# A change to a kernel

A Trainium2 kernel in Tile. Each change is traced through the code before it is run; then its result is given, and at the end why.

## The inputs

From the reference program:

~~~python
D_MODEL = 4096
BATCH = 1
SEQ = 256
DEPTH = 1
N_META = 16
ATTN_HEADS = 16
HEAD_DIM = 128
D_ATTN = ATTN_HEADS * HEAD_DIM
D_CONV = D_MODEL - D_ATTN
CONV_GROUPS = 16
CONV_WIDTH = 3
D_MIX = D_ATTN + D_CONV
D_IN = 4 * D_ATTN + 4 * D_CONV
Q_BLOCK = 128
EPS = 1e-6
kernel_name = "hymba_stickbreak_shortconv_hybrid"
_drawn_inputs = setup_inputs
def setup_inputs(seed: int = 0) -> dict:
    key = jax.random.key(seed)
    ks = jax.random.split(key, 10)
    f32 = jnp.float32
    x = jax.random.normal(ks[0], (BATCH, SEQ, D_MODEL), f32)
    meta_tokens = jax.random.normal(ks[1], (N_META, D_MODEL), f32)
    norm_g = 1.0 + 0.01 * jax.random.normal(ks[2], (DEPTH, D_MODEL), f32)
    w_in = jax.random.normal(ks[3], (DEPTH, D_MODEL, D_IN), f32) * (D_MODEL ** -0.5)
    conv_w = jax.random.normal(ks[4], (DEPTH, CONV_WIDTH, D_CONV), f32) * (CONV_WIDTH ** -0.5)
    attn_norm_g = 1.0 + 0.01 * jax.random.normal(ks[5], (DEPTH, D_ATTN), f32)
    conv_norm_g = 1.0 + 0.01 * jax.random.normal(ks[6], (DEPTH, D_CONV), f32)
    w_out = jax.random.normal(ks[7], (DEPTH, D_MIX, D_MODEL), f32) * (D_MIX ** -0.5)
    final_norm_g = 1.0 + 0.01 * jax.random.normal(ks[8], (D_MODEL,), f32)
    return {"x": x, "meta_tokens": meta_tokens, "norm_g": norm_g, "w_in": w_in,
            "conv_w": conv_w, "attn_norm_g": attn_norm_g, "conv_norm_g": conv_norm_g,
            "w_out": w_out, "final_norm_g": final_norm_g}
def setup_inputs(seed=0):
    import zlib
    import numpy as np
    out = dict(_drawn_inputs(seed))
    spreads = {}
    factors = {'norm_g': 4.176, 'attn_norm_g': 8.0, 'conv_norm_g': 8.0, 'final_norm_g': 5.659}
    for name, (base, spread) in spreads.items():
        noise = np.random.default_rng([zlib.crc32(name.encode()), seed]).standard_normal(out[name].shape)
        drawn = base * np.exp(spread * noise) if base else spread * noise
        out[name] = __import__('jax').numpy.asarray(drawn.astype(out[name].dtype))
    for name, factor in factors.items():
        out[name] = (out[name] * factor).astype(out[name].dtype)
    return out
~~~

## The kernel

This version passes the check below. Parts that the changes do not touch are left out, as marked.

~~~python
import math
from contextlib import ExitStack
import concourse.bass as bass
import concourse.tile as tile
from concourse import mybir
from concourse._compat import with_exitstack
F32 = mybir.dt.float32
F32R = mybir.dt.float32r
I32 = mybir.dt.int32
AF = mybir.ActivationFunctionType
ALU = mybir.AluOpType
AX = mybir.AxisListType
P = 128
D = 4096
KC = D // P
SEQ = 256
META = 16
L = SEQ + META
XROW = 320
HEADS = 16
UNITS = 32
UNITS_PER = 16
GROUPS = 8
EPS = 1e-6
ZW = 416
NEG = -1.0e30
SEED = float(0x5F1FFFF9)
NA = 2.38924456
NB = 0.703952253
RS = -0.375 * NB
WARM = 10
LOADS, SPLITS, RING = 8, 5, 6
HELD = (1, 4, 7, 10, 13)
LENT = (2, 5, 8, 11, 14, 15, 6, 3, 9)
SJ = (2, 1, 5, 4, 8, 11, 7, 14, 15, 10, 6, 13, 3, 9)
OUT_ORDER = (0, 1, 2, 3, 8, 4, 9, 5, 10, 6, 11, 7, 12, 13, 14, 15)
OUT_FIRST = (0, 1, 2, 3, 4, 5, 6, 7, 8, 9, 14, 10, 15, 11, 12, 13)
OUT_SJ = (8, 9, 10, 11, 12, 13)
MIXED = {(0, "A"): 1, (1, "B"): 2, (3, "A"): 3, (5, "B"): 4, (7, "B"): 5, (11, "A"): 6}
def hwid(g):
    return 384 if g == GROUPS + 3 else 512
def sevens(g):
    return OUT_SJ[1:4] if g == GROUPS else OUT_SJ if g > GROUPS else SJ if g else ()
def seven(g, j):
    return j in sevens(g)
def in_pieces():
    out, zone = [], []
    def pair(g, j):
        for q in "ABTU" if seven(g, j) else "AB":
            out.append((q, g, j))
    def block(u, b, kcs):
        for kc in kcs:
            out.append(("p", (u, b), kc))
    def blocks_of(g, pairs):
        return [(2 * g + u, b, kcs) for u, b in pairs for kcs in ((0, 1), (2, 3))]
    first = ((0, 0), (0, 1), (0, 2), (0, 3), (1, 0), (1, 1), (1, 2))
    last = ((1, 3),)
    for g in range(GROUPS):
        plain = [j for j in range(KC // 2) if not seven(g, j)]
        left = blocks_of(g - 1, last) if g else []
        for n, j in enumerate(plain):
            if left:
                block(*left.pop(0))
            pair(g, j)
            if g == 0 and 4 <= j < 13:
                out.append(("x", j - 4))
        zone += [("R", g)] * (len(out) - len(zone))
        todo = blocks_of(g, first)
        for j in sevens(g):
            pair(g, j)
            block(*todo.pop(0))
        for t in todo:
            block(*t)
        zone += [("S", g)] * (len(out) - len(zone))
    for i, t in enumerate(blocks_of(GROUPS - 1, last)):
        block(*t)
        if i:
            out.append(("m", 0))
    zone += [("Z", GROUPS - 1)] * (len(out) - len(zone))
    return out, zone
G0, CW0, AG0, CG0, NPAR = 0, 32, 80, 96, 112
@with_exitstack
def kernel_body(ctx, tc, xt, xin, xm, par, fg, w1, w2, out):
    nc = tc.nc
    const = ctx.enter_context(tc.tile_pool(name="const", bufs=1))
    wk = ctx.enter_context(tc.tile_pool(name="wk", bufs=1))
    wp = ctx.enter_context(tc.tile_pool(name="wp", bufs=4))
    wp.tile([P, 56], F32, name="pad_w", bufs=1)
    wk.tile([P, 32], F32, name="pad_wk")
    pp = ctx.enter_context(tc.tile_pool(name="pp", bufs=1, space=bass.MemoryType.PSUM))
    dp = ctx.enter_context(tc.tile_pool(name="dp", bufs=1, space=bass.MemoryType.DRAM))
    turn = [0]
    free = [[4, 5, 6, 7]]
    hd = {}
    def bank(nm, i=None):
        if i is None:
            i = free[0][turn[0] % len(free[0])]
            turn[0] += 1
        return pp.tile([P, 512], F32, tag=f"b{i}", name=nm)
    ones = wk.tile([P, P], F32, tag="zl0", name="ones")
    nc.vector.memset(ones, 1.0 / P)
    warm = bank("warm")
    for _ in range(WARM):
        nc.tensor.matmul(out=warm[:, :P], lhsT=ones, rhs=ones, start=True, stop=True)
    pt = const.tile([P, NPAR], F32, name="pt")
    nc.sync.dma_start(out=pt, in_=par)
    pieces, zone = in_pieces()
    ends, fin, top = {}, {}, {}
    for i, p in enumerate(pieces):
        if p[0] == "p":
            ends[p[1]] = i
        elif p[0] in "ABTU":
            top[p[1]] = i
        if p[0] == "p" and zone[i][0] == "S":
            fin[p[1][0] // 2] = i
    n1 = len(pieces)
    for g in range(GROUPS, GROUPS + 4):
        for at_, j in enumerate(OUT_ORDER if g > GROUPS else OUT_FIRST):
            for q in "ABTU" if seven(g, j) else "AB":
                pieces.append((q, g, j))
                if g == GROUPS and (at_, q) in MIXED:
                    pieces.append(("m", MIXED[at_, q]))
        fin[g] = len(pieces) - 1
    for kc in range(8):
        pieces.append(("o", 8, kc))
    n = len(pieces)
    real = [i for i, p in enumerate(pieces) if p[0] in "ABTUpo"]
    nth = {i: sum(k < i for k in real) for i in range(n)}
    where, c1, c2 = {}, 0, 0
    for i, p in enumerate(pieces):
        if p[0] in "pAB" and i < n1:
            where[i] = w1[c1]
            c1 += 1
        elif p[0] in "ABo":
            where[i] = w2[c2]
            c2 += 1
    sumd = {j: dp.tile([P, 2, 4, P], F32, name=f"sumd{j}") for j in LENT}
    mixd = [dp.tile([P, 4, SEQ], F32, name=f"mixd{g}") for g in range(GROUPS - 1)]
    ident = const.tile([P, P], F32, name="ident")
    nc.vector.memset(ident, 0.0)
    nc.gpsimd.affine_select(out=ident, in_=ident, pattern=[[-1, P]], compare_op=ALU.not_equal, fill=1.0,
                            base=0, channel_multiplier=1)
    eight = const.tile([P, META], F32, name="eight")
    nc.vector.memset(eight, 1.0)
    nc.gpsimd.affine_select(out=eight, in_=eight, pattern=[[-8, META]], compare_op=ALU.is_ge, fill=0.0,
                            base=0, channel_multiplier=1)
    nc.gpsimd.affine_select(out=eight, in_=eight, pattern=[[8, META]], compare_op=ALU.is_ge, fill=0.0,
                            base=7, channel_multiplier=-1)
    at = const.tile([P, 4 * P], F32, name="at")
    nc.vector.memset(at[:, :P], 0.0)
    a3 = const.tile([META, P], F32, name="a3")
    nc.vector.memset(a3, 0.0)
    zmask = const.tile([P, L], F32, name="zmask")
    nc.vector.memset(zmask, 0.0)
    nc.gpsimd.affine_select(out=zmask[:, L - P:], in_=zmask[:, L - P:], pattern=[[-1, P]],
                            compare_op=ALU.is_gt, fill=NEG, base=0, channel_multiplier=1)
    one = const.tile([P, 1], F32, name="one")
    nc.vector.memset(one, 1.0)
    half = const.tile([P, 1], F32, name="half")
    nc.vector.memset(half, 0.5)
    rstd = const.tile([P, L], F32, name="rstd")
    rt = const.tile([P, 2], F32, name="rt")
    rq = const.tile([P, 2], F32, name="rq")
    rt2 = const.tile([P, 2], F32, name="rt2")
    fac = const.tile([P, 8], F32, name="fac")
    sq9 = const.tile([P, 9], F32, name="sq9")
# ... lines 167 to 179 left out
    def small(nm):
        return [wk.tile([P, 8], F32, tag=f"sm{i}", name=f"{nm}{i}") for i in range(3)]
    xctx = ExitStack()
    xp = xctx.enter_context(tc.tile_pool(name="xp", bufs=1, side="right"))
    xs = [xp.tile([P, 4, 2, XROW], F32R, name=f"xs{j}") for j in range(8)]
    xp.tile([P, 40], F32, name="pad_x")
    sctx = ExitStack()
    sp = sctx.enter_context(tc.tile_pool(name="sp", bufs=1))
    S = {j: sp.tile([P, 2, 4, P], F32R, name=f"sum{j}") for j in HELD}
    xr = {}
    def load_x(j, parts=1):
        t = wk.tile([P, 2, L], F32, tag="cb0" if j % 2 else "cq", name=f"xr{j}")
        for i in range(parts):
            c = slice(2 * i // parts, 2 * (i + 1) // parts)
            nc.sync.dma_start(out=t[:, c, :], in_=xt[:, 2 * j + c.start:2 * j + c.stop, :])
        xr[j] = t
    def prep_x(j, parts=1):
        t = xr.pop(j)
        x = xs[j // 2][:, 2 * (j % 2):2 * (j % 2) + 2, :, :L]
        for i in range(2):
            g = pt[:, G0 + 2 * j + i:G0 + 2 * j + i + 1]
            if i or parts == 2:
                nc.vector.tensor_scalar(out=t[:, i, :], in0=t[:, i, :], scalar1=g, scalar2=None, op0=ALU.mult)
            else:
# ... lines 204 to 212 left out
    def lent(j):
        return sp.tile([P, 2, 4, P], F32R, tag="lent", name=f"lent{j}", bufs=2)
    def late_sums(j):
        x = xs[j // 2][:, 2 * (j % 2):2 * (j % 2) + 2, :, META:L].bitcast(F32)
        t = wk.tile([P, 2, SEQ], F32, tag="cb1", name=f"xt{j}")
        nc.vector.tensor_tensor(out=t, in0=x[:, :, 0], in1=x[:, :, 1], op=ALU.add)
        d = lent(j)
        f = raw_sums(t, j)
        yield 2
        nc.scalar.copy(out=d[:, 0], in_=f)
        yield 1
        nc.vector.tensor_tensor(out=d[:, 1], in0=f, in1=d[:, 0].bitcast(F32), op=ALU.subtract)
        yield 1
        nc.sync.dma_start(out=sumd[j], in_=d.bitcast(F32))
    def kept_sums(d, t, j):
        f = raw_sums(t, f"o{j}")
        yield 2
        nc.scalar.copy(out=d[:, 0], in_=f)
        yield 1
        nc.vector.tensor_tensor(out=d[:, 1], in0=f, in1=d[:, 0].bitcast(F32), op=ALU.subtract)
    def raw_sums(t, j):
        a11, a21 = t[:, 0, :P], t[:, 0, P:]
        a12, a22 = t[:, 1, :P], t[:, 1, P:]
        f = wk.tile([P, 4, P], F32, tag="u2", name=f"sf{j}", bufs=2)
        v = nc.gpsimd
        v.tensor_tensor(out=f[:, 0, :], in0=a21, in1=a22, op=ALU.subtract)
        v.tensor_tensor(out=f[:, 2, :], in0=a11, in1=a21, op=ALU.subtract)
        v.tensor_tensor(out=f[:, 1, :], in0=f[:, 0, :], in1=a11, op=ALU.subtract)
        v.tensor_tensor(out=f[:, 3, :], in0=a12, in1=f[:, 1, :], op=ALU.add)
        return f
    def token_sums(dst, t, j):
        f = raw_sums(t, j)
        nc.scalar.copy(out=dst[:, 0], in_=f)
        nc.vector.tensor_tensor(out=dst[:, 1], in0=f, in1=dst[:, 0].bitcast(F32), op=ALU.subtract)
    mixh, mixl = [], []
    def open_mix(g0):
        if g0 == 0:
            sctx.close()
        mixp = ctx.enter_context(tc.tile_pool(name=f"mixp{g0}", bufs=1))
        mixh.extend(mixp.tile([P, 4, SEQ], F32R, name=f"mixh{g}") for g in range(g0, g0 + 4))
        mixl.extend(mixp.tile([P, 4, SEQ], F32R, name=f"mixl{g}") for g in range(g0, g0 + 4))
    raws, splits, S2 = {}, {}, {}
    def load(i):
        p = pieces[i]
        if p[0] in "TU":
            return
        if p[:2] == ("A", 0) and p[2] > 0:
            load_x(p[2])
        if p[0] == "A" and 0 < p[1] < GROUPS and p[2] in LENT and seven(*p[1:]):
            S[p[2]] = lent(p[2])
            nc.sync.dma_start(out=S[p[2]].bitcast(F32), in_=sumd[p[2]])
        t = wp.tile([P, 1024], F32, tag="raw", name=f"raw{i}", bufs=5)
        raws[i] = t
        if p[0] == "x":
            if p[1] < 8:
                r, c = divmod(p[1], 4)
                nc.sync.dma_start(out=t, in_=xin[r * P:(r + 1) * P, c * 1024:(c + 1) * 1024])
            else:
                nc.sync.dma_start(out=t[:, :512], in_=xm)
        elif p[0] == "m":
            nc.sync.dma_start(out=t.rearrange("p (a b) -> p a b", a=4), in_=mixd[p[1]])
        elif i < 2:
            for h in range(2):
                nc.sync.dma_start(out=t[:, 512 * h:512 * h + 512], in_=where[i][:, 512 * h:512 * h + 512])
                if i == 0 and h == 0:
                    nc.sync.dma_start(out=xr[0][:, 1:, :], in_=xt[:, 1:2, :])
        else:
            w = 2 * hwid(p[1]) if p[0] in "AB" else 1024
            nc.sync.dma_start(out=t[:, :w], in_=where[i][:, :w])
    sums = {}
    def split(i):
        p = pieces[i]
        if p[:2] == ("A", 0):
            prep_x(p[2], 2 if p[2] == 0 else 1)
        parts = 2 if i < 2 else 1
        if p[0] == "x":
            t = raws.pop(i)
            w = 1024 if p[1] < 8 else 512
            nc.scalar.activation(out=t[:, :w], in_=t[:, :w], func=AF.Square, accum_out=sq9[:, p[1]:p[1] + 1])
            return
        if p[0] == "m":
            t = raws.pop(i).rearrange("p (a b) -> p a b", a=4)
            h, lo = mixh[p[1]], mixl[p[1]]
            nc.scalar.copy(out=h, in_=t)
            for q in range(2):
                j = 2 * p[1] + q
                if j in OUT_SJ:
                    if j < 12:
                        S2[j] = fgs["pool"].tile([P, 2, 4, P], F32R, tag=f"keep{j - 8}", name=f"osum{j}")
                    else:
                        S2[j] = wk.tile([P, 2, 4, P], F32R, tag="cq" if j == 12 else "cb0", name=f"osum{j}")
                    later(now[0], kept_sums, S2[j], t[:, 2 * q:2 * q + 2], j)
            return lambda: nc.vector.tensor_tensor(out=lo, in0=t, in1=h.bitcast(F32), op=ALU.subtract)
        t = sums.pop(p) if p[0] in "TU" else raws.pop(i)
        two = p[0] in "AB" and seven(p[1], p[2])
        hw = hwid(p[1]) if p[0] in "ABTU" else 512
        w = hw if two and p[0] == "B" else 2 * hw
        if n - 8 <= i < n - RING:
            h, lo = (fgs["pool"].tile([P, 1024], F32R, tag=f"keep{2 * (i - n + 8) + q}", name=f"keep{i}_{q}")
                     for q in range(2))
        else:
            h = wp.tile([P, 1024], F32R, tag="wh", name=f"wh{i}", bufs=RING)
            lo = wp.tile([P, 1024], F32R, tag="wl", name=f"wl{i}", bufs=RING)
        splits[i] = (h, lo)
        def low(c):
            nc.vector.tensor_tensor(out=lo[:, c], in0=t[:, c], in1=h[:, c].bitcast(F32), op=ALU.subtract)
        for q in range(parts):
            c = slice(q * w // parts, (q + 1) * w // parts)
            nc.scalar.copy(out=h[:, c], in_=t[:, c])
            if parts == 2:
                low(c)
        if parts == 2:
            return
        if two and p[0] == "A":
            sums[p] = t
        elif two:
            s = wp.tile([P, 1024], F32, tag="tt", name=f"t{i}", bufs=1)
            sums[("T",) + p[1:]], sums[("U",) + p[1:]] = s, t
        def rest():
            if not two or p[0] == "A":
                low(slice(0, w))
                return
            a = sums.pop(("A",) + p[1:])
            c1, c2 = slice(0, hw), slice(hw, 2 * hw)
            nc.vector.tensor_tensor(out=s[:, :2 * hw].rearrange("p (a b) -> p a b", a=2),
                                    in0=a[:, :2 * hw].rearrange("p (a b) -> p a b", a=2),
                                    in1=t[:, c2].unsqueeze(1).broadcast_to([P, 2, hw]), op=ALU.add)
            nc.vector.tensor_tensor(out=t[:, c2], in0=a[:, c2], in1=s[:, c1], op=ALU.add)
            low(c1)
            nc.vector.tensor_tensor(out=t[:, c1], in0=t[:, c1], in1=t[:, c2], op=ALU.add)
        return rest
    psum = {}
    def mm_k(ps, b, k, h, lo):
        x = xs[k // 4][:, k % 4, :, :L]
        s = 0 if b < 2 else META - 2
        o = ps[:, s:L]
        nc.tensor.matmul(out=o, lhsT=h, rhs=x[:, 0, s:], start=k == 0, stop=False)
        nc.tensor.matmul(out=o, lhsT=h, rhs=x[:, 1, s:], start=False, stop=False)
        nc.tensor.matmul(out=o, lhsT=lo, rhs=x[:, 0, s:], start=False, stop=k == KC - 1)
    def mm_p(key, j, a, h, lo):
        o = psum[key][:, :hwid(key[0])]
        last = left[key] == 1
        nc.tensor.matmul(out=o, lhsT=a[1], rhs=h, start=key not in begun, stop=False)
        begun.add(key)
        nc.tensor.matmul(out=o, lhsT=a[0], rhs=h, start=False, stop=False)
        nc.tensor.matmul(out=o, lhsT=a[0], rhs=lo, start=False, stop=last)
        left[key] -= 1
    begun, left = set(), {}
    D11, D12, D21, D22, P1, P5, P7, P6 = range(8)
    USES = {"A": (P1, D12), "B": (D11,), "T": (P5, P7), "U": (D21, P6)}
    def works(i):
        _, g, j = pieces[i]
        lo_, hi_ = slice(0, hwid(g)), slice(hwid(g), 2 * hwid(g))
        def a(t, kk):
            k = 2 * j + kk
            if g >= GROUPS:
                return [m[k // 4][:, k % 4, t * P:(t + 1) * P] for m in (mixh, mixl)]
            return [xs[k // 4][:, k % 4, q, META + t * P:META + (t + 1) * P] for q in range(2)]
        if not seven(g, j):
            return {"A": ((D11, a(0, 0), lo_), (D21, a(1, 0), lo_), (D12, a(0, 1), hi_), (D22, a(1, 1), hi_)),
                    "B": ((D11, a(0, 1), lo_), (D21, a(1, 1), lo_), (D12, a(0, 0), hi_), (D22, a(1, 0), hi_))}
        def s(q):
            t = (S2 if g >= GROUPS else S)[j]
            return [t[:, 0, q - 1], t[:, 1, q - 1]]
        return {"A": ((P1, a(0, 0), lo_), (D12, s(4), hi_)), "B": ((D11, a(0, 1), lo_),),
                "T": ((P5, s(1), lo_), (P7, s(3), hi_)), "U": ((D21, a(1, 1), lo_), (P6, s(2), hi_))}
    for q, g, j in (p for p in pieces if p[0] in "ABTU"):
        for o in USES[q] if seven(g, j) else (D11, D21, D12, D22):
            left[g, o] = left.get((g, o), 0) + 1
    def mm_in(i):
        p = pieces[i]
        if p[0] in "xm":
            return
        wh, wl = splits.pop(i)
        if p[0] == "p":
            _, (u, b), kc = p
            if kc == 0:
                psum[u, b, "p"] = bank(f"mm{u}_{b}", block_bank(i))
            for kk in range(8):
                c = slice(kk * P, (kk + 1) * P)
                mm_k(psum[u, b, "p"], b, kc * 8 + kk, wh[:, c], wl[:, c])
            return
        for q, st, c in works(i)[p[0]]:
            key = p[1], q
            if key not in begun:
                psum[key] = bank(f"P{q}_{p[1]}", (q + 4 * p[1]) % 8)
            mm_p(key, p[2], st, wh[:, c], wl[:, c])
    def block_bank(i):
        kind, g = zone[i]
        (u, b), d = pieces[i][1], 4 * (g % 2)
        if kind == "R":
            return 4 - d
        if kind == "Z":
            return d + 2 * ((2 * u + b) % 2)
        return d + D22 if g else (4, 5, 6, 0, 1, 2, 4)[4 * u + b]
    def spare(i):
        kind, g = zone[i] if i < n1 else ("Z", GROUPS - 1)
        d = 4 * (g % 2)
        if kind == "R":
            return [(4 - d + q) % 8 for q in (3, 1, 2)] if g else [7]
        if kind == "Z":
            return [d + 3, d + 1]
        return [d + D22] if g else [7]
    tasks, now = [], [0]
    def later(at, fn, *args):
        tasks.append((at, fn, args))
    def run_tasks(i):
        while True:
            ready = [t for t in tasks if t[0] <= i]
            if not ready:
                return
            t = min(ready, key=lambda t: t[0])
            tasks.remove(t)
            g = t[2] if t[1] is None else t[1](*t[2])
            if g is not None:
                k = next(g, None)
                if k is not None:
                    tasks.append((after(i, k), None, g))
    V, A, G, T = nc.vector, nc.scalar, nc.gpsimd, nc.tensor
    def finish_stats():
        sst = wk.tile([P, 8], F32, tag="sm3", name="sst")
# ... lines 434 to 436 left out
        rep = wk.tile([P, 3, P], F32, tag="u2", name="rep", bufs=2)
# ... lines 438 to 443 left out
        m = wk.tile([P, L], F32, tag="zm", name="xmean")
        V.tensor_scalar(out=m, in0=ss[:, :L], scalar1=1.0 / 32.0, scalar2=None, op0=ALU.mult)
        x, y, t = (wk.tile([P, L], F32, tag=q, name=f"st{q}", bufs=2 if q == "u2" else 1) for q in ("u2", "zl0", "kT1"))
# ... lines 447 to 456 left out
    def blocks(dst, src, n, i):
        d = dst.rearrange("p (c x) -> p c x", c=n)
        s = src.rearrange("p (c x) -> p c x", c=n)
        for j in range(4):
            A.copy(out=d[32 * j:32 * j + 32, :, 32 * i:32 * i + 32], in_=s[32 * i:32 * i + 32, :, 32 * j:32 * j + 32])
    cy = {}
    def k_block(u, src):
        kt = wk.tile([P, L], F32, tag=f"kT{u % 2}", name=f"kT{u}")
        V.tensor_tensor(out=kt, in0=src, in1=rstd, op=ALU.mult)
        hd[u, "k"] = kt
    def v_block(u, src, at_):
        vt = wk.tile([P, L + META], F32, tag="vt", name=f"vt{u}")
        G.memset(vt[:, L:L + META], 0.0)
        V.tensor_tensor(out=vt[:, :L], in0=src, in1=rstd, op=ALU.mult)
        def vtrans():
            y = wk.tile([P, 416], F32, tag="zs", name=f"yv{u}")
            V.transpose(out=y[:, :L + META], in_=vt[:, :L + META])
            yield 1
            vv = wk.tile([P, 2 * P], F32, tag=f"vv{u % 2}", name=f"vv{u}")
            for i in range(4):
                blocks(vv, y[:, :2 * P], 2, i)
                yield 1
            v3 = wk.tile([META, P], F32, tag=f"v3{u % 2}", name=f"v3{u}")
            for i in range(4):
                A.copy(out=v3[:, 32 * i:32 * i + 32], in_=y[32 * i:32 * i + META, 2 * P:2 * P + 32])
            hd[u, "v"] = (vv, v3)
        later(at_, vtrans)
    def c_block(u, src):
        c = wk.tile([P, SEQ + 2], F32, tag="cc", name=f"cc{u}")
        V.tensor_tensor(out=c, in0=src, in1=rstd[:, META - 2:], op=ALU.mult)
        hd[u, "c"] = c
    def h_block(u, src, at_):
        c = hd.pop((u, "c"))
        V.tensor_tensor(out=c, in0=src, in1=c, op=ALU.mult)
        def conv():
            V.tensor_tensor(out=c, in0=c, in1=rstd[:, META - 2:], op=ALU.mult)
            yield 1
            y = wk.tile([P, SEQ], F32, tag=f"cy{u % 2}", name=f"cy{u}")
            w = [pt[:, CW0 + 3 * u + i:CW0 + 3 * u + i + 1] for i in range(3)]
            A.mul(out=y, in_=c[:, 0:SEQ], mul=w[0])
            yield 1
            V.scalar_tensor_tensor(out=y, in0=c[:, 1:SEQ + 1], scalar=w[1], in1=y, op0=ALU.mult, op1=ALU.add)
            V.scalar_tensor_tensor(out=y, in0=c[:, 2:SEQ + 2], scalar=w[2], in1=y, op0=ALU.mult, op1=ALU.add)
            cy[u] = y
        later(at_, conv)
    def plain_block(u, b, e):
        ps = psum.pop((u, b, "p"))
        if b == 0:
            k_block(u, ps[:, :L])
        elif b == 1:
            v_block(u, ps[:, :L], after(e, 1))
        elif b == 2:
            c_block(u, ps[:, META - 2:L])
        else:
            h_block(u, ps[:, META - 2:L], after(e, 1))
    gr = {}
    def open_rows(g):
        cb = wk.tile([P, 2, 512], F32, tag=f"cb{g % 2}", name=f"cb{g}")
        gr[g] = dict(cb=cb)
        if g:
            A.copy(out=cb[:, 1], in_=psum.pop((g, D22)))
    def evict(g):
        s = gr[g]
        cq = s["cq"] = wk.tile([P, 2, 512], F32, tag="cq", name=f"cq{g}")
        cb = s["cb"]
        if g:
            p1, p5, p7, p6 = (psum.pop((g, q)) for q in (P1, P5, P7, P6))
            A.copy(out=cq[:, 0], in_=p1)
            V.tensor_tensor(out=cb[:, 0], in0=p6, in1=cq[:, 0], op=ALU.add)
            V.tensor_tensor(out=cq[:, 1], in0=p7, in1=cb[:, 0], op=ALU.add)
            V.tensor_tensor(out=cb[:, 1], in0=p5, in1=cb[:, 1], op=ALU.add)
            V.tensor_tensor(out=cb[:, 0], in0=p5, in1=cb[:, 0], op=ALU.subtract)
            V.tensor_tensor(out=cb[:, 1], in0=cb[:, 1], in1=cq[:, 1], op=ALU.subtract)
        for q, d in ((D11, cq[:, 0]), (D21, cq[:, 1]), (D12, cb[:, 0])):
            if g:
                V.tensor_tensor(out=d, in0=psum.pop((g, q)), in1=d, op=ALU.add)
            else:
                A.copy(out=d, in_=psum.pop((g, q)))
        if not g:
            A.copy(out=cb[:, 1], in_=psum.pop((g, D22)))
        for c, q in (("cq", "h"), ("cb", "c")):
            v = s[c].rearrange("p t (u w x) -> p t u w x", u=2, w=2)
            s[q] = v[:, :, :, 0, :], v[:, :, :, 1, :]
    def silu(g, q):
        z = gr[g][q][1]
        s = wk.tile([P, 2, 2, P], F32, tag="u2", name=f"sg{q}{g}", bufs=2)
        for t in range(2):
            A.activation(out=s[:, t], in_=z[:, t], func=AF.Sigmoid, scale=rt[:, t:t + 1])
            G.tensor_tensor(out=z[:, t], in0=z[:, t], in1=s[:, t], op=ALU.mult)
    def conv_out(g):
        bb, z = gr[g]["c"]
        for t in range(2):
            G.tensor_tensor(out=z[:, t], in0=z[:, t], in1=bb[:, t], op=ALU.mult)
            for u in range(2):
                y = cy[2 * g + u].rearrange("p (t x) -> p t x", t=2)
                G.tensor_tensor(out=z[:, t, u], in0=z[:, t, u], in1=y[:, t], op=ALU.mult)
    def squares(g, q):
        y = gr[g][q][1]
        if "ss" not in gr[g]:
            gr[g]["ss"] = wk.tile([P, 8], F32, tag="sm3", name=f"ss{g}")
        ss = gr[g]["ss"]
        j = wk.tile([P, P], F32, tag="junk", name=f"j{q}{g}")
        f = 0 if q == "h" else 4
        for t in range(2):
            for u in range(2):
                c = f + 2 * u + t
                A.activation(out=j, in_=y[:, t, u], func=AF.Square, scale=(rt if q == "h" else rt2)[:, t:t + 1],
                             accum_out=ss[:, c:c + 1])
    def norm(g):
        ss = gr[g]["ss"]
        V.tensor_scalar(out=ss, in0=ss, scalar1=1.0 / P, scalar2=None, op0=ALU.mult)
        r = rsqrt_raw(ss, 8, EPS, *small(f"n{g}_"))
        V.tensor_tensor(out=ss, in0=r, in1=fac, op=ALU.mult)
        for f, q in ((0, "h"), (4, "c")):
            yield 1
            y = gr[g][q][1]
            for t in range(2):
                for u in range(2):
                    c = f + 2 * u + t
                    A.mul(out=y[:, t, u], in_=y[:, t, u], mul=ss[:, c:c + 1])
    def mix_t(g, q, u, o):
        y = gr[g][q][1]
        for t in range(2):
            T.transpose(out=o[:, t * P:(t + 1) * P], in_=y[:, t, u], identity=ident)
    def mix_out(g, q, us, o):
        m0 = 0 if q == "h" else 2
        gc = AG0 if q == "h" else CG0
        for i, u in enumerate(us):
            p = o[:, i * SEQ:(i + 1) * SEQ]
            gn = pt[:, gc + 2 * g + u:gc + 2 * g + u + 1]
            if g < GROUPS - 1:
                m = wk.tile([P, SEQ], F32, tag="u2", name=f"mf{q}{g}_{u}", bufs=2)
                A.mul(out=m, in_=p, mul=gn)
                A.dma_start(out=mixd[g][:, m0 + u, :], in_=m)
            else:
                h, lo = mixh[g][:, m0 + u, :], mixl[g][:, m0 + u, :]
                A.mul(out=h, in_=p, mul=gn)
                V.scalar_tensor_tensor(out=lo, in0=p, scalar=gn, in1=h.bitcast(F32), op0=ALU.mult, op1=ALU.subtract)
    def q_t(g):
        q = gr[g]["h"][0]
        o = bank(f"qT{g}")
        for u in range(2):
            for t in range(2):
                c = (2 * u + t) * P
                T.transpose(out=o[:, c:c + P], in_=q[:, t, u], identity=ident)
        yield 1
        A.copy(out=q, in_=o.rearrange("p (u t x) -> p t u x", u=2, t=2))
    def scores(g):
# ... lines 605 to 612 left out
        for u in range(2):
            zm[u] = (wk.tile([P, 512], F32, tag="u2", name=f"zm{g}_{u}", bufs=2) if u else
                     wk.tile([P, 448], F32, tag="zm", name=f"zm{g}_{u}"))[:, :ZW]
            l[u] = wk.tile([P, 448], F32, tag=f"zl{u}", name=f"zl{g}_{u}")[:, :ZW]
# ... lines 617 to 627 left out
    def weights(g, u):
        zm, l = gr[g].pop(("z", u))
        s = wk.tile([P, 416], F32, tag="zs", name=f"zs{g}_{u}")
# ... lines 631 to 636 left out
        za = wk.tile([P, 512], F32, tag="u2", name=f"za{g}_{u}", bufs=2) if u else wk.tile([P, 448], F32, tag="zm", name=f"za{g}_{u}")
# ... lines 638 to 640 left out
        A.activation(out=a, in_=s[:, :288].rearrange("p (a b) -> p a b", a=2)[:, :, :P], func=AF.Exp)
        A.activation(out=za[:, :P], in_=s[:, 272:400], func=AF.Exp)
        A.activation(out=za[:, 3 * P:3 * P + META], in_=s[:, P:P + META], func=AF.Exp)
        A.activation(out=za[:, 3 * P + 32:3 * P + 32 + META], in_=s[:, 400:], func=AF.Exp)
        gr[g]["za", u] = za
    def trans(g, u):
        za = gr[g].pop(("za", u))
        y = wk.tile([P, 448], F32, tag=f"zl{u}", name=f"ya{g}_{u}")
        V.transpose(out=y, in_=za)
        yield 1
        for i in range(4):
            blocks(at[:, P:], y[:, :3 * P], 3, i)
            if i < 3 and (g < GROUPS - 1 or i == 1):
                yield 1
        V.tensor_copy(out=at[:META, P - META:P], in_=y[96:96 + META, 400:416])
        V.tensor_copy(out=a3[:, P - META:], in_=y[96:96 + META, 432:448])
    def po_mm(g, u, o):
        vv, v3 = hd[2 * g + u, "v"]
        T.matmul(out=o[:, :P], lhsT=at[:, 2 * P:3 * P], rhs=vv[:, :P], start=True, stop=False)
        T.matmul(out=o[:, :P], lhsT=at[:, :P], rhs=vv[:, P:], start=False, stop=True)
        T.matmul(out=o[:, P:SEQ], lhsT=at[:, 3 * P:], rhs=vv[:, :P], start=True, stop=False)
        T.matmul(out=o[:, P:SEQ], lhsT=at[:, P:2 * P], rhs=vv[:, P:], start=False, stop=False)
        T.matmul(out=o[:, P:SEQ], lhsT=a3, rhs=v3, start=False, stop=True)
    def po_out(g, u, o):
        gt = gr[g]["h"][1][:, :, u]
        V.tensor_tensor(out=gt, in0=o[:, :SEQ].rearrange("p (t x) -> p t x", t=2), in1=gt, op=ALU.mult)
    def conv_t(us):
        o = bank(f"ct{us[0]}")
        for n, u in enumerate(us):
            for t in range(2):
                T.transpose(out=o[:, n * SEQ + t * P:n * SEQ + (t + 1) * P], in_=cy[u][:, t * P:(t + 1) * P], identity=ident)
        yield 1
        for n, u in enumerate(us):
            A.copy(out=cy[u], in_=o[:, n * SEQ:(n + 1) * SEQ])
    def po(g, u):
        o = bank(f"po{g}_{u}")
        po_mm(g, u, o)
        yield 1
        po_out(g, u, o)
    def mix(g, q):
        o = bank(f"mx{q}{g}")
        for u in range(2):
            mix_t(g, q, u, o[:, u * SEQ:(u + 1) * SEQ])
        yield 1
        mix_out(g, q, (0, 1), o)
    def after(i, k):
        return real[min(nth[i] + k, len(real) - 1)]
    def slot(g, c):
        return pieces.index(("B", g, sevens(g)[c]))
    def plan_group(g):
        f = fin[g]
        e = ends[2 * g + 1, 3]
        end = g == GROUPS - 1
        later(after(f, 1), silu, g, "h")
        later(after(f, 1), q_t, g)
        later(after(f, 2), silu, g, "c")
        later(after(f, 3), scores, g)
        later(after(f, 6), weights, g, 0)
        later(after(f, 8), weights, g, 1)
        later(after(f, 8), trans, g, 0)
        if end:
            later(after(e, 5), conv_t, (2 * g, 2 * g + 1))
            later(after(e, 7), conv_out, g)
            later(after(f, 11), po, g, 0)
            later(after(f, 11), trans, g, 1)
            later(after(f, 14), po, g, 1)
            later(after(f, 16), squares, g, "h")
            later(after(f, 17), squares, g, "c")
            later(after(f, 18), norm, g)
            later(after(f, 20), mix, g, "h")
            later(after(f, 21), mix, g, "c")
            return
        t = [slot(g + 1, c) for c in range(len(SJ))]
        later(t[2], po, g, 0)
        later(after(t[2], 1), trans, g, 1)
        later(t[4], po, g, 1)
        later(t[5], squares, g, "h")
        later(t[6], conv_t, (2 * g, 2 * g + 1))
        later(after(t[6], 2), conv_out, g)
        later(t[8], squares, g, "c")
        later(t[9], norm, g)
        later(t[10], mix, g, "h")
        later(t[12], mix, g, "c")
    res, fgs, acc, sqs = [], {}, [], []
    def open_tail():
        hd["w_out"] = True
        xctx.close()
        open_mix(4)
        tp = ctx.enter_context(tc.tile_pool(name="tp", bufs=1, side="right"))
        res.extend(tp.tile([P, D], F32, name=f"res{t}") for t in range(2))
        acc.extend(tp.tile([P, 1], F32, name=f"acc{t}") for t in range(2))
        sqs.extend(tp.tile([P, 1], F32, name=f"sq{t}") for t in range(4))
        fgs["pool"] = tp
        for q in range(4):
            tp.tile([P, 1024], F32R, tag=f"keep{q}", name=f"none{q}")
        tp.tile([P, 22], F32, name="pad_k")
    def cols(nb):
        return (nb * 512, 512) if nb < 6 else (3072 + (nb - 6) * 384, 384 if nb < 8 else 256)
    def load_res(nb):
        c, w = cols(nb)
        for t in range(2):
            nc.sync.dma_start(out=res[t][:, c:c + w], in_=xin[t * P:(t + 1) * P, c:c + w])
        if nb % 2 == 0:
            fgs["tile"] = wk.tile([P, 1024], F32, tag="cb1", name=f"fg{nb}")
        o = 512 * (nb % 2)
        f = fgs["tile"][:, o:o + w]
        nc.sync.dma_start(out=f, in_=fg[:, c:c + w].broadcast_to([P, w]))
        fgs[nb] = f
    def out_sums(g):
        c, hw = 1024 * (g - GROUPS), hwid(g)
        p1, p5, p7, p6 = (psum.pop((g, q))[:, :hw] for q in (P1, P5, P7, P6))
        (r11, r12), (r21, r22) = ([res[t][:, c + hw * q:c + hw * q + hw] for q in range(2)] for t in range(2))
        s = wk.tile([P, 512], F32, tag="u2", name=f"os{g}", bufs=2)[:, :hw]
        A.copy(out=s, in_=p1)
        V.tensor_tensor(out=r11, in0=p1, in1=r11, op=ALU.add)
        V.tensor_tensor(out=s, in0=p6, in1=s, op=ALU.add)
        V.tensor_tensor(out=r12, in0=p5, in1=r12, op=ALU.add)
        V.tensor_tensor(out=r12, in0=r12, in1=s, op=ALU.subtract)
        V.tensor_tensor(out=s, in0=p7, in1=s, op=ALU.add)
        V.tensor_tensor(out=r22, in0=p5, in1=r22, op=ALU.add)
        V.tensor_tensor(out=r21, in0=r21, in1=s, op=ALU.add)
        V.tensor_tensor(out=r22, in0=r22, in1=s, op=ALU.subtract)
    def mm_out(i, ts):
        _, nb, kc = pieces[i]
        wh, wl = splits[i]
        _, w = cols(nb)
# ... lines 767 to 781 left out
    def out_block(nb, t):
        c, w = cols(nb)
        r = res[t][:, c:c + w]
        y = wk.tile([P, 512], F32, tag="u2", name=f"y{nb}_{t}", bufs=2)[:, :w]
        V.tensor_tensor(out=y, in0=psum.pop(("o", nb, t))[:, :w], in1=r, op=ALU.add)
        j = bank(f"junk{nb}_{t}")[:, :w] if nb == 8 else y
        if nb < 8:
            V.tensor_tensor(out=r, in0=y, in1=fgs[nb][:, :w], op=ALU.mult)
        q = (sqs[2 * (nb % 2) + t] if nb < 8 else sqs[t]) if nb else acc[t]
        A.activation(out=j, in_=y, func=AF.Square, accum_out=q)
        if nb == 8:
            V.tensor_tensor(out=r, in0=y, in1=fgs[nb][:, :w], op=ALU.mult)
        if 0 < nb < 8:
            later(after(now[0], 2 * (nb % 2) + t + 1), add_up, nb, t, q)
    def out_blocks(g):
        nb = 2 * (g - GROUPS)
        for q, b, t in ((D11, 0, 0), (D12, 1, 0), (D21, 0, 1), (D22, 1, 1)):
            psum["o", nb + b, t] = psum.pop((g, q))
        for b in range(2):
            for t in range(2):
                out_block(nb + b, t)
    def add_up(nb, t, q):
        V.tensor_tensor(out=acc[t], in0=acc[t], in1=q, op=ALU.add)
        if nb == 7:
            V.tensor_scalar(out=acc[t], in0=acc[t], scalar1=1.0 / D, scalar2=EPS, op0=ALU.mult, op1=ALU.add)
    def finish(t):
        x, xb, y, ys, u = (const.tile([P, 1], F32, name=f"fin{t}_{i}") for i in range(5))
# ... lines 809 to 817 left out
        v.tensor_scalar(out=u, in0=u, scalar1=-10.0 / 3.0, scalar2=u, op0=ALU.add, op1=ALU.mult)
        v.tensor_scalar(out=u, in0=u, scalar1=5.0, scalar2=ys, op0=ALU.add, op1=ALU.mult)
        c = 0
        for w, eng in ((256, v), (512, nc.scalar), (1024, v), (1024, nc.scalar), (1280, v)):
            r = res[t][:, c:c + w]
            if eng is v:
                v.tensor_scalar(out=r, in0=r, scalar1=u, scalar2=None, op0=ALU.mult)
            else:
                nc.scalar.mul(out=r, in_=r, mul=u)
            nc.sync.dma_start(out=out[t * P:(t + 1) * P, c:c + w], in_=r)
            c += w
    load_x0 = wk.tile([P, 2, L], F32, tag="cq", name="xr0")
    nc.sync.dma_start(out=load_x0[:, :1, :], in_=xt[:, :1, :])
    xr[0] = load_x0
    loaded, halved = 0, 0
    for g in range(GROUPS):
        plan_group(g)
    for q, j in enumerate(LENT):
        later(after(top[0], 5 * q // 2 + 1), late_sums, j)
    tasks.sort(key=lambda t: t[0])
    later(top[0], finish_stats)
    plain_end = {g: max(i for i in range(n1) if pieces[i][0] == "B" and pieces[i][1] == g and not seven(*pieces[i][1:]))
                 for g in range(GROUPS)}
    rest = []
    def lows():
        while rest:
            rest.pop(0)()
    for i in range(1 - SPLITS, n):
        ahead = min(4, max(0, i - (n - 16) + 5))
        while loaded < min(i + LOADS + ahead + 1, n):
            load(loaded)
            loaded += 1
        until = min(i + SPLITS + ahead + 1, n)
        if i == top[0] + 1:
            fixed = ExitStack()
            fixed.enter_context(tc.manual_schedule())
        if i == n - 8:
            fixed.close()
        now[0] = i
        p = pieces[max(i, 0)]
        if i >= 0:
            if "all" not in hd:
                free[0] = spare(i)
            if i < n1 or p[0] in "ABTUm":
                mm_in(i)
        while halved < until:
            lows()
            r = split(halved)
            halved += 1
            if r:
                rest.append(r)
        if i <= top[0]:
            lows()
        if i < 0:
            continue
        if i < n1:
            if p[0] == "p" and p[2] == 3:
                later(i + 1, plain_block, *p[1], i)
            if i in plain_end.values():
                later(i + 1, open_rows, p[1])
            if i in top.values():
                later(i + 1, evict, p[1])
                if p[1] == GROUPS - 1:
                    open_mix(0)
            if i == n1 - 1:
                open_tail()
        elif p[0] in "ABTUm":
            g = p[1]
            if p[0] == "U" and p[2] == sevens(g)[-1]:
                later(i + 1, out_sums, g)
            if p[0] == "B" and p[2] in (10, 6):
                load_res(2 * (g - GROUPS) + (p[2] == (6 if g > GROUPS else 10)))
            if i == fin[g]:
                later(i + 1, out_blocks, g)
        elif p[0] == "o":
            if "all" not in hd:
                hd["all"], turn[0], free[0] = True, 0, list(range(8))
            _, nb, kc = p
            final = nb == 8
            mm_out(i, (0,) if final else (0, 1))
            if kc == 3:
                load_res(nb)
            if kc == 7:
                for t in (0,) if final else (0, 1):
                    out_block(nb, t)
        run_tasks(i)
        lows()
    assert not tasks
    finish(0)
    for i in range(n - 8, n):
        mm_out(i, (1,))
    out_block(8, 1)
    finish(1)
def _w1(w_in, np):
    w = w_in.reshape(KC, P, 8, HEADS, P).transpose(2, 3, 1, 0, 4)
    q, k, v, g, b, c, h, z = w
    kinds = (k, v, c, h)
    out = []
    for p in in_pieces()[0]:
        if p[0] in "AB":
            us = 2 * p[1], 2 * p[1] + 1
            n1 = [t[u] for u in us for t in (q, g)]
            n2 = [t[u] for u in us for t in (b, z)]
            k1, k2 = (2 * p[2], 2 * p[2] + 1)[::1 if p[0] == "A" else -1]
            out.append(np.concatenate([t[:, k1] for t in n1] + [t[:, k2] for t in n2], axis=1))
        elif p[0] == "p":
            (u, kind), kc = p[1:]
            out.append(kinds[kind][u][:, 8 * kc:8 * kc + 8].reshape(P, 1024))
    return np.ascontiguousarray(np.stack(out))
def kernel(**inputs):
    import numpy as np
    import concourse.bacc as bacc
    from concourse.bass_utils import run_bass_kernel_spmd
    x = np.ascontiguousarray(np.asarray(inputs["x"])[0])
    meta = np.asarray(inputs["meta_tokens"])
# ... lines 933 to 935 left out
    w1 = _w1(w_in, np)
    w = w_out.reshape(2, GROUPS, 2, P, D).transpose(1, 0, 2, 3, 4).reshape(UNITS, P, D)
    out = []
    for c in range(0, 4096, 1024):
        hw = hwid(GROUPS + c // 1024)
        for j in OUT_ORDER if c else OUT_FIRST:
            m1, m2 = w[2 * j], w[2 * j + 1]
            for a, b in ((m1, m2), (m2, m1)):
                t = np.zeros((P, 1024), w.dtype)
                t[:, :2 * hw] = np.concatenate([a[:, c:c + hw], b[:, c + hw:c + 2 * hw]], axis=1)
                out.append(t)
    thin = w[:, :, 3840:].reshape(8, 4, P, 256).transpose(0, 2, 1, 3).reshape(8, P, 1024)
    w2 = np.concatenate([np.stack(out), thin], axis=0)
# ... lines 949 to 954 left out
    arrays = {
        "xt": np.ascontiguousarray(xt),
        "xin": x,
        "xm": np.ascontiguousarray(meta.reshape(P, 512)),
        "par": np.ascontiguousarray(par),
        "fg": np.ascontiguousarray(np.asarray(inputs["final_norm_g"]).reshape(1, D)),
# ... lines 961 to 964 left out
    args = [nc.dram_tensor(n, a.shape, mybir.dt.from_np(a.dtype), kind="ExternalInput").ap()
            for n, a in arrays.items()]
    o = nc.dram_tensor("out", (SEQ, D), F32, kind="ExternalOutput").ap()
# ... lines 968 to 972 left out
~~~

## The check

Each version is built for the chip and then run in the instruction-level simulator with its race detector on. The run must end, and the outputs must be finite and agree with the reference within bounds. A version can fail by a data race, a semaphore race, a deadlock, NaN or inf, wrong values, a read of memory that it has not written, or a refusal by the build. The simulator fills memory that was never written with NaN and refuses most reads of bytes that still belong to an earlier tile. Tile gives a tile its slot at its first write; tiles of one tag take their slots in the order in which the code first writes them, while other ready work may be reordered; a deadlock over slots is found when the kernel is built.

## Change 1, to the kernel above

~~~diff
--- before.py
+++ after.py
@@ -33,10 +33,10 @@
 HELD = (1, 4, 7, 10, 13)
 LENT = (2, 5, 8, 11, 14, 15, 6, 3, 9)
 SJ = (2, 1, 5, 4, 8, 11, 7, 14, 15, 10, 6, 13, 3, 9)
-OUT_ORDER = (0, 1, 2, 3, 8, 4, 9, 5, 10, 6, 11, 7, 12, 13, 14, 15)
-OUT_FIRST = (0, 1, 2, 3, 4, 5, 6, 7, 8, 9, 14, 10, 15, 11, 12, 13)
+OUT_ORDER = (0, 1, 8, 2, 9, 3, 10, 4, 11, 5, 12, 6, 13, 7, 14, 15)
+OUT_FIRST = (0, 1, 2, 3, 4, 5, 6, 7, 8, 12, 9, 14, 10, 15, 11, 13)
 OUT_SJ = (8, 9, 10, 11, 12, 13)
-MIXED = {(0, "A"): 1, (1, "B"): 2, (3, "A"): 3, (5, "B"): 4, (7, "B"): 5, (11, "A"): 6}
+MIXED = {(0, "A"): 1, (1, "B"): 2, (3, "A"): 3, (6, "B"): 4, (7, "B"): 6, (9, "A"): 5}
 def hwid(g):
     return 384 if g == GROUPS + 3 else 512
 def sevens(g):
@@ -120,6 +120,8 @@
                 pieces.append((q, g, j))
                 if g == GROUPS and (at_, q) in MIXED:
                     pieces.append(("m", MIXED[at_, q]))
+                if g == GROUPS and (at_, q) == (14, "A"):
+                    pieces.append(("k", 6))
         fin[g] = len(pieces) - 1
     for kc in range(8):
         pieces.append(("o", 8, kc))
@@ -269,7 +271,7 @@
                 nc.sync.dma_start(out=t, in_=xin[r * P:(r + 1) * P, c * 1024:(c + 1) * 1024])
             else:
                 nc.sync.dma_start(out=t[:, :512], in_=xm)
-        elif p[0] == "m":
+        elif p[0] in "mk":
             nc.sync.dma_start(out=t.rearrange("p (a b) -> p a b", a=4), in_=mixd[p[1]])
         elif i < 2:
             for h in range(2):
@@ -290,17 +292,19 @@
             w = 1024 if p[1] < 8 else 512
             nc.scalar.activation(out=t[:, :w], in_=t[:, :w], func=AF.Square, accum_out=sq9[:, p[1]:p[1] + 1])
             return
-        if p[0] == "m":
+        if p[0] in "mk":
             t = raws.pop(i).rearrange("p (a b) -> p a b", a=4)
+            if p[0] == "k":
+                for q in range(2):
+                    S2[12 + q] = wk.tile([P, 2, 4, P], F32R, tag="cb0" if q else "cq", name=f"osum{12 + q}")
+                    later(now[0], kept_sums, S2[12 + q], t[:, 2 * q:2 * q + 2], 12 + q)
+                return
             h, lo = mixh[p[1]], mixl[p[1]]
             nc.scalar.copy(out=h, in_=t)
             for q in range(2):
                 j = 2 * p[1] + q
-                if j in OUT_SJ:
-                    if j < 12:
-                        S2[j] = fgs["pool"].tile([P, 2, 4, P], F32R, tag=f"keep{j - 8}", name=f"osum{j}")
-                    else:
-                        S2[j] = wk.tile([P, 2, 4, P], F32R, tag="cq" if j == 12 else "cb0", name=f"osum{j}")
+                if j in OUT_SJ and j < 12:
+                    S2[j] = fgs["pool"].tile([P, 2, 4, P], F32R, tag=f"keep{j - 8}", name=f"osum{j}")
                     later(now[0], kept_sums, S2[j], t[:, 2 * q:2 * q + 2], j)
             return lambda: nc.vector.tensor_tensor(out=lo, in0=t, in1=h.bitcast(F32), op=ALU.subtract)
         t = sums.pop(p) if p[0] in "TU" else raws.pop(i)
@@ -381,7 +385,7 @@
             left[g, o] = left.get((g, o), 0) + 1
     def mm_in(i):
         p = pieces[i]
-        if p[0] in "xm":
+        if p[0] in "xmk":
             return
         wh, wl = splits.pop(i)
         if p[0] == "p":
@@ -692,23 +696,23 @@
         e = ends[2 * g + 1, 3]
         end = g == GROUPS - 1
         later(after(f, 1), silu, g, "h")
-        later(after(f, 1), q_t, g)
+        later(after(f, 2), q_t, g)
         later(after(f, 2), silu, g, "c")
-        later(after(f, 3), scores, g)
-        later(after(f, 6), weights, g, 0)
-        later(after(f, 8), weights, g, 1)
-        later(after(f, 8), trans, g, 0)
+        later(after(f, 4), scores, g)
+        later(after(f, 7), weights, g, 0)
+        later(after(f, 9), weights, g, 1)
+        later(after(f, 9), trans, g, 0)
         if end:
             later(after(e, 5), conv_t, (2 * g, 2 * g + 1))
             later(after(e, 7), conv_out, g)
-            later(after(f, 11), po, g, 0)
-            later(after(f, 11), trans, g, 1)
-            later(after(f, 14), po, g, 1)
-            later(after(f, 16), squares, g, "h")
+            later(after(f, 12), po, g, 0)
+            later(after(f, 12), trans, g, 1)
+            later(after(f, 16), po, g, 1)
             later(after(f, 17), squares, g, "c")
-            later(after(f, 18), norm, g)
-            later(after(f, 20), mix, g, "h")
-            later(after(f, 21), mix, g, "c")
+            later(after(f, 18), squares, g, "h")
+            later(after(f, 19), norm, g)
+            later(after(f, 21), mix, g, "h")
+            later(after(f, 22), mix, g, "c")
             return
         t = [slot(g + 1, c) for c in range(len(SJ))]
         later(t[2], po, g, 0)
@@ -717,8 +721,8 @@
         later(t[5], squares, g, "h")
         later(t[6], conv_t, (2 * g, 2 * g + 1))
         later(after(t[6], 2), conv_out, g)
-        later(t[8], squares, g, "c")
-        later(t[9], norm, g)
+        later(after(t[7], 2), squares, g, "c")
+        later(t[8], norm, g)
         later(t[10], mix, g, "h")
         later(t[12], mix, g, "c")
     res, fgs, acc, sqs = [], {}, [], []
@@ -858,7 +862,7 @@
         if i >= 0:
             if "all" not in hd:
                 free[0] = spare(i)
-            if i < n1 or p[0] in "ABTUm":
+            if i < n1 or p[0] in "ABTUmk":
                 mm_in(i)
         while halved < until:
             lows()
@@ -881,12 +885,13 @@
                     open_mix(0)
             if i == n1 - 1:
                 open_tail()
-        elif p[0] in "ABTUm":
+        elif p[0] in "ABTUmk":
             g = p[1]
             if p[0] == "U" and p[2] == sevens(g)[-1]:
                 later(i + 1, out_sums, g)
-            if p[0] == "B" and p[2] in (10, 6):
-                load_res(2 * (g - GROUPS) + (p[2] == (6 if g > GROUPS else 10)))
+            late = (14, 15) if g == GROUPS else (10, 6)
+            if p[0] == "B" and p[2] in late:
+                load_res(2 * (g - GROUPS) + late.index(p[2]))
             if i == fin[g]:
                 later(i + 1, out_blocks, g)
         elif p[0] == "o":
~~~

### Trace

1. Diff in order.
 - `OUT_ORDER`, `OUT_FIRST`: piece order of the output product and, through the same names in `kernel`, the order of `w2`.
 - `MIXED`: m4 to (6,B), m6 to (7,B), m5 to (9,A).
 - New piece `("k", 6)` after (14,A) of group 8. It loads `mixd[6]` again into a `raw` slot, makes S2[12] and S2[13] in tags cq and cb0, and starts `kept_sums` (tag u2).
 - m6 no longer makes sums.
 - `mm_in` and the main loop accept k.
 - `plan_group`: q_t, scores, weights and trans one step later; the group 7 tail moved; c squares and norm earlier for g<7.
 - `load_res` in group 8 moves to j=14 and 15.

2. Does k disturb an index table? `real` takes "ABTUpo", `where` takes "pAB" or "ABo", and `left` takes "ABTU", so none counts it. `nth` covers every i. In the loop `g = p[1]` is 6, and fin[6] lies before n1, so no `out_blocks` fires. `w2` advances only over A, B and o, and `kernel` stacks by the same tuples. Closed.

3. Positions. After f = fin[7] come p,p,p,p,m0, so N = n1 = f+6 and A0 is the 5th real piece after f (r5).
 - m1 N+1, m2 N+5, m3 N+9, m4 N+17, m6 N+20, A8 N+21 (r21), A12 N+23 (r23), m5 N+24.
 - A9 N+26 (r25), T9 r27, U9 r28, A14 N+30 (r29), A10 N+32 (r31), A15 N+36 (r35).
 - A11 N+38 (r37), k N+39, B11 N+40, U11 N+42, A13 N+43, B13 N+44 (r42).

4. Is each mix half written before use? A piece is split five iterations ahead.
 - j=8 at N+21 needs m4, split at N+12. j=12 at N+23 needs m6, split at N+15. j=10 at N+32 needs m5, split at N+19.
 - j=6,7 need m3; j=4,5 need m2; both are earlier.
 - S2[9] starts at N+12 (r14), with its copy at r16 and subtract at r17, before r25. S2[10] and S2[11] run r20 to r23, before r31.
 - S2[12] and S2[13] start at N+34 (r33) and end at r36. In group 8, `OUT_SJ[1:4]` is 9,10,11, so 12 and 13 are plain there; group 9 reads the sums first. All ordered.

5. mixh[7] is written by `mix_out` itself.
 - norm runs at 19, scales h at 20 and c at 21. mix h transposes at 21 and writes at 22; mix c transposes at 22 and writes at 23.
 - A14 at r29 reads rows 0,1 and A15 at r35 reads rows 2,3. Both come later.

6. Is the tail order inside group 7 sound?
 - trans 0 takes 9, 10, 11; po 0 at 12 is listed before trans 1 at 12, whose blocks write `at` at 13 and 14. po 1 is at 16, its product at 17.
 - squares h at 18 follows that product. squares c at 17 follows conv_out, at e+7 = r11. Whichever `squares` runs first makes `ss`, so the swap leaves no missing key.
 - Parts of scores and weights are left out. Their starts all move by one together, so their mutual order holds.

7. PSUM banks 7 and 5 are the spares there, and group 8's P5 and P6 have banks q=5 and 7. They begin at T9 (r27) and U9 (r28). The last spare use, mix c, is read out at r23, and conv_t is copied at r10. Is q_t at f+2 a hazard with the last S block in bank 7? Its `plain_block` runs at f+1, earlier than q_t now.

8. For g<7, zone R has eight reals: p,p,A,B,p,p,A,B. Spares 4-d+{3,1,2} become P6, P5, P7 of the next group at f+11 and f+12.
 - scores must have set ("z",1) before weights 1, which shifts from 8 to 9. So the bank calls behind it precede the T piece.
 - trans 0 ends at f+13; po 0 is at t[2] = f+22. squares c at t[7]+2 follows conv_out at t[6]+2, and norm at t[8] is four reals after it, since a unit has six. Closed.

9. Tag u2 has two slots, and each sums piece takes both. za for u=1 is read by trans 1 at r12; m4's pair lives r14 to r17, m5's r20 to r23, k's r33 to r36. out_sums(8) takes one at N+43 (r41). No third tile is live. zm1 and za1 precede r14.

10. `raw` has five slots, and k falls between A11 and B11, where A11's raw stays held until B11's `rest`. On loading piece L, unsplit pieces are L-3 to L-1. With L = A13 (N+43), live raws are A11 and B11, since T and U own none. k's raw is read by `raw_sums` in the `run_tasks` of its own split iteration. It fits.

11. cq and cb0 for S2[12] and S2[13]: cq last held gr[7] rows, read by mix h at r21; cb0 held gr[6]. Their first writes come at r35. Both are 4 KiB, as before. mixd[6] was finished in group 7's slots, before k's load at N+31.

12. `load_res`: nb 0 at B14 (N+31), nb 1 at B15 (N+37), even first, so `fgs["tile"]` exists. Is cb1 free? mix c reads gr[7]'s cb at r22, before r30. out_sums(8) runs at N+43, after both loads. For g>8, B10 is at place 6 and B6 at 11, before U13 at place 12; the index is 0 then 1 as before.

13. `out_sums` fires on U of `sevens(g)[-1]`: 13 for g>8, with 8 to 12 all earlier in `OUT_ORDER`; 11 for g=8, after 9 and 10. Later pieces 7, 14, 15 are plain and touch only D banks. Group 9's D banks 4 to 7 begin at N+45, after out_sums(8) at N+43. Its P1 (bank 0) begins at A8, N+49; out_blocks(8) is issued at N+45. The earlier place of 8 still follows it.

14. End of group 11: U13 is n-15, out_sums at n-14, so banks 0 to 3 are issued free before the o pieces at n-8. The keep tags are rewritten from iteration n-17; the last use of S2[11] is the U of j=11, earlier. At n-14, n-5's wh copy waits for n-13's matmul, whose operands were split earlier, so there is no cycle. The allocation in `mm_out` is left out.

15. Weighing: no fault was found. The riskiest new access is k's sums in cq, cb0 and u2; the schedule r33 to r36, between mix c at r23 and out_sums at r41, closes it. Some doubt remains over hidden lines of scores and weights. The forecast is a pass.

Verdict before the run: it passes the check (chance of passing: 85 in 100).

### Result

The version passed the check.

## Why change 1 passed

A near version deadlocked:

~~~text
DeadlockException: Deadlock detected!
Tile fg0_16319 (needed by I-16320, InstDMACopy from kernel.py::751) is waiting for a slot of tag 'cb1' of pool 'wk' (bufs=1); all of that tag's slots are held by cb7_14041.
If the tiles on a line above must be live at the same time, raise bufs= for their tag or give some of them another tag.
  line 972, in kernel: with tile.TileContext(nc) as tc:
~~~

From that version to this one:

~~~diff
--- before.py
+++ after.py
@@ -890,6 +890,7 @@
             if p[0] == "U" and p[2] == sevens(g)[-1]:
                 later(i + 1, out_sums, g)
-            if p[0] == "B" and p[2] in (10, 6):
-                load_res(2 * (g - GROUPS) + (p[2] == (6 if g > GROUPS else 10)))
+            late = (14, 15) if g == GROUPS else (10, 6)
+            if p[0] == "B" and p[2] in late:
+                load_res(2 * (g - GROUPS) + late.index(p[2]))
             if i == fin[g]:
                 later(i + 1, out_blocks, g)
~~~

The riskiest place is tag `cb1`. It has one slot, holding `cb7` until `mix(7, "c")` transposes it at r22 (22 real pieces after `fin[7]`), and `load_res(0)` then puts `fg0` there. `late = (14, 15) if g == GROUPS else (10, 6)` moves that load to B14, r30.

The near version loaded at B6, r18, piece N+16. By then pieces through N+24 were loaded (`LOADS` is 8). The `A.mul` that scales the c rows runs at r21, N+21, after the split copies through N+26 (`SPLITS` is 5). Those need raws N+25 and N+26, whose `nc.sync.dma_start` comes behind the `fg0` DMA. So `fg0` waits for `cb7`, and `cb7` waits on loads behind `fg0`. The message names `fg0_16319`, `cb1` and `cb7_14041`; the closing arc through the load queue is likely, resting on the written order under `tc.manual_schedule()`.

The kernel before the change also loaded at B6, there N+17. Loads reached N+25, and the c scaling at r20, N+19, needed splits only through N+24. That margin protected it.

The rule, from code and message: under `tc.manual_schedule()`, a one-slot tile's next DMA must not precede, in the same queue, loads that its old tile's last readers need.

On a chip. No chip run of this version is shown, and a pass in the simulator leaves that open.

The trace in hindsight. The forecast was right. Step 12 decided it: it set "mix c reads gr[7]'s cb at r22, before r30", which recounts correctly, with B14 at N+31 and B15 at N+37. It did not follow the load queue, which would show why r18 fails. Step 8's bank order inside `scores` and `weights`, and the `mm_out` banks of step 14, rested on left-out lines; the pass settles them for the simulator only.

To carry over. When a schedule shift delays the last reader of a one-slot tile, recheck the DMA that reuses the slot: count how many loads are already queued ahead of it and how many the delayed reader's engine needs first.
